# A change to a kernel

A Trainium2 kernel in Tile. Each change is traced through the code before it is run; then its result is given, and at the end why.

## The inputs

From the reference program:

~~~python
D_MODEL = 1024
BATCH = 1
SEQ = 512
DEPTH = 2
N_RET_HEADS = 4
RET_HEAD_DIM = 128
RET_WIDTH = N_RET_HEADS * RET_HEAD_DIM
POOL_WINDOWS = (2, 4, 8, 16)
POOL_GROUP_DIM = 128
POOL_WIDTH = len(POOL_WINDOWS) * POOL_GROUP_DIM
MIX_WIDTH = RET_WIDTH + POOL_WIDTH
IN_WIDTH = 4 * RET_WIDTH + POOL_WIDTH
CHUNK = 128
ROPE_BASE = 10000.0
CONV_WIDTH = 31
D_FF = -(-8 * D_MODEL // (3 * 256)) * 256
EPS = 1e-6
N_EVEN = (DEPTH + 1) // 2
N_ODD = DEPTH // 2
kernel_name = "retention_pool_conformer_hybrid"
_drawn_inputs = setup_inputs
def setup_inputs(seed: int = 0) -> dict:
    key = jax.random.key(seed)
    ks = jax.random.split(key, 24)
    f32 = jnp.float32
    def dense(k, shape, fan_in):
        return jax.random.normal(k, shape, f32) * (fan_in ** -0.5)
    def gain(k, shape):
        return 1.0 + 0.05 * jax.random.normal(k, shape, f32)
    def bias(k, shape):
        return 0.01 * jax.random.normal(k, shape, f32)
    return {
        "x": jax.random.normal(ks[0], (BATCH, SEQ, D_MODEL), f32),
        "positions": jnp.broadcast_to(jnp.arange(SEQ, dtype=jnp.int32), (BATCH, SEQ)),
        "mixer_norm_g": gain(ks[1], (DEPTH, D_MODEL)),
        "ffn_norm_g": gain(ks[2], (DEPTH, D_MODEL)),
        "final_norm_g": gain(ks[3], (D_MODEL,)),
        "ret_w_in": dense(ks[4], (N_EVEN, D_MODEL, IN_WIDTH), D_MODEL),
        "ret_norm_g": gain(ks[5], (N_EVEN, RET_WIDTH)),
        "pool_w": dense(ks[6], (N_EVEN, len(POOL_WINDOWS), POOL_GROUP_DIM, POOL_GROUP_DIM), POOL_GROUP_DIM),
        "pool_scale": gain(ks[7], (N_EVEN, POOL_WIDTH)),
        "mix_w_out": dense(ks[8], (N_EVEN, MIX_WIDTH, D_MODEL), MIX_WIDTH),
        "conv_w_pw1": dense(ks[9], (N_ODD, D_MODEL, 2 * D_MODEL), D_MODEL),
        "conv_b_pw1": bias(ks[10], (N_ODD, 2 * D_MODEL)),
        "conv_w_dw": dense(ks[11], (N_ODD, CONV_WIDTH, D_MODEL), CONV_WIDTH),
        "conv_b_dw": bias(ks[12], (N_ODD, D_MODEL)),
        "conv_ln_g": gain(ks[13], (N_ODD, D_MODEL)),
        "conv_ln_b": bias(ks[14], (N_ODD, D_MODEL)),
        "conv_w_pw2": dense(ks[15], (N_ODD, D_MODEL, D_MODEL), D_MODEL),
        "conv_b_pw2": bias(ks[16], (N_ODD, D_MODEL)),
        "ffn_w_gate": dense(ks[17], (DEPTH, D_MODEL, D_FF), D_MODEL),
        "ffn_w_up": dense(ks[18], (DEPTH, D_MODEL, D_FF), D_MODEL),
        "ffn_w_down": dense(ks[19], (DEPTH, D_FF, D_MODEL), D_FF),
    }
def setup_inputs(seed=0):
    import zlib
    import numpy as np
    out = dict(_drawn_inputs(seed))
    spreads = {}
    factors = {'ret_norm_g': 2.747,
     'conv_b_pw1': 8.0,
     'conv_b_dw': 6.593,
     'conv_ln_b': 22.095,
     'conv_b_pw2': 8.0,
     'pool_scale': 2.719,
     'conv_ln_g': 3.551}
    for name, (base, spread) in spreads.items():
        noise = np.random.default_rng([zlib.crc32(name.encode()), seed]).standard_normal(out[name].shape)
        drawn = base * np.exp(spread * noise) if base else spread * noise
        out[name] = __import__('jax').numpy.asarray(drawn.astype(out[name].dtype))
    for name, factor in factors.items():
        out[name] = (out[name] * factor).astype(out[name].dtype)
    return out
~~~

## The kernel

This version passes the check below. Parts that the changes do not touch are left out, as marked.

~~~python
import itertools
from contextlib import ExitStack
import numpy as np
import concourse.bass as bass
import concourse.tile as tile
from concourse import mybir
from concourse._compat import with_exitstack
F32 = mybir.dt.float32
F32R = mybir.dt.float32r
I32 = mybir.dt.int32
AF = mybir.ActivationFunctionType
ALU = mybir.AluOpType
PSUM = bass.MemoryType.PSUM
P = 128
D = 1024
S = 512
KT = D // P
NT = S // P
# ... lines 19 to 21 left out
FH = FT // 2
NSTD = 3
GROUPS = [range(h + i, h + j) for h in (0, FH) for i, j in ((0, 3), (3, 7), (7, 11))]
CW = 31
EPS = 1e-6
CHUNK = 2048
AHEAD = 1
WARM = 9
FULL = slice(0, S)
NDVE = 3
HALVES = (slice(0, S // 2), slice(S // 2, S))
_VEC = {}
# ... lines 34 to 36 left out
    _VEC[_n] = (_at, _c)
    _at += _c
NVEC = _at
# ... lines 40 to 48 left out
def _parts(bits, n):
# ... lines 50 to 53 left out
    rest = Fraction(num, den)
    for _ in range(n):
# ... lines 56 to 68 left out
def trunk(ctx: ExitStack, tc: tile.TileContext, a: dict):
    nc = tc.nc
    const = ctx.enter_context(tc.tile_pool(name="const", bufs=1))
    sm = ctx.enter_context(tc.tile_pool(name="sm", bufs=2))
# ... lines 73 to 77 left out
    paux = ctx.enter_context(tc.tile_pool(name="paux", bufs=2, space=PSUM))
    dr = ctx.enter_context(tc.tile_pool(name="dr", bufs=2, space=bass.MemoryType.DRAM))
    vec = const.tile([P, NVEC], F32, name="vec")
    con = const.tile([P, NCON], F32, name="con")
    vg = const.tile([P, KT], F32, name="vg")
    def V(name, i=0, n=1):
        o, _ = _VEC[name]
        return vec[:, o + i:o + i + n]
# ... lines 86 to 105 left out
    def start_load():
        i = state["started"]
        if i >= len(plan):
            return
        state["started"] += 1
        name, j, kt, c = plan[i]
        raw = wp.tile([P, CHUNK], F32, tag="wr", name=f"wr{i}", bufs=AHEAD + 1)
        if (name, c) == ("w_pw2", 512):
            for q in range(2):
                nc.sync.dma_start(raw.rearrange("p (k c) -> p k c", c=c)[:, :, 256 * q:256 * (q + 1)],
                                  a[name][q].rearrange("p (k c) -> p k c", c=256)[:, kt * j:kt * (j + 1), :])
        else:
            nc.sync.dma_start(raw[:, :kt * c], a[name][j])
        raws[i] = raw
    BESIDE = (48, 16)
    def split_tiles(i, beside=False):
        t = wp.tile([P, P + 2 * CHUNK], F32R, tag=f"w{i % 2}", name=f"w{i}", bufs=1)
        at = [P + n * CHUNK - (BESIDE[n] if beside else 0) for n in range(2)]
# ... lines 124 to 163 left out
    def feature_major(ps, wh, wl, xh, xl, cols=FULL, between={}, ks=range(KT)):
# ... lines 165 to 170 left out
    def high_first(ps, wh, wl, xh, xl, cols, ks, k0=0):
# ... lines 172 to 182 left out
        nc.scalar.activation(h, src, AF.Identity, scale=scale)
# ... lines 184 to 212 left out
        for _ in range(3):
# ... lines 214 to 220 left out
    def token_sums(acc, cols=FULL, by=1):
        ps = paux.tile([P, S], F32, tag="aux", name="ps_ms")
# ... lines 223 to 228 left out
        for t in range(n):
            at = cols.start + t * P
            nc.tensor.matmul(ps[:, t:t + 1], lhsT=acc[:, at:at + P], rhs=ones, start=True, stop=True)
        return ps[:, :n]
    def spread(v, name, out=None):
        n = v.shape[1]
        ps = paux.tile([P, S], F32, tag="aux", name=f"ps_{name}")
        for t in range(n):
            nc.tensor.matmul(ps[:, t * P:(t + 1) * P], lhsT=v[:, t:t + 1].to_broadcast([P, P]),
                             rhs=ident, start=True, stop=True)
        if out is None:
            out = wk.tile([P, n * P], F32, tag=f"bc_{name}", name=f"bc_{name}", bufs=1)
        nc.scalar.copy(out, ps[:, :n * P])
        return out
    def spread_row(v, name, tokens="(p t) -> p t"):
        row = dr.tile([S], F32, tag="row", name=f"row_{name}")
        out = wk.tile([P, S], F32, tag=f"bc_{name}", name=f"bc_{name}", bufs=1)
        nc.sync.dma_start(row.rearrange(tokens, t=NT), v)
# ... lines 247 to 250 left out
        nc.vector.tensor_scalar(v, token_sums(acc, by=NT), 0.5 / D, 0.5 * EPS, ALU.mult, ALU.add)
# ... lines 252 to 254 left out
    def pair(name):
        return pmm.tile([P, 2, S], F32, tag="mm", name=name)
    def add_residual(j, ps, gain=None, acc=None, bias=None, sign=ALU.add):
# ... lines 258 to 264 left out
        if acc is not None:
            for i in range(2):
                k = 2 * j + i
                if gain is not None:
# ... lines 269 to 273 left out
    def mixer():
        with ExitStack() as m:
            mx = m.enter_context(tc.tile_pool(name="mx", bufs=1, reuse_waits="tile"))
# ... lines 277 to 279 left out
            ang = mx.tile([P, HS], F32, tag="win", name="ang", bufs=2)
            kq = mx.tile([P, HS], F32, tag="win", name="kq", bufs=2)
# ... lines 282 to 284 left out
            pss = [pair(f"ps_qk{j}") for j in range(2)]
            raw = [wp.tile([P, CHUNK], F32, tag="wr", name=f"wr{i}", bufs=AHEAD + 1) for i in range(2)]
            ws = [split_tiles(i) for i in range(2)]
            state.update(started=2, next=2, used=2)
# ... lines 289 to 296 left out
            def w_lo(i, k, n=1):
                nc.vector.tensor_tensor(ws[i][1][:, rows(k, n)], raw[i][:, rows(k, n)],
                                        ws[i][0][:, rows(k, n)].bitcast(F32), ALU.subtract)
            def x_hi(k):
                nc.scalar.activation(xgh[k], X[:, k, :], AF.Identity, scale=vg[:, k:k + 1])
            def x_lo(k):
                nc.vector.scalar_tensor_tensor(xgl[k], X[:, k, :], vg[:, k:k + 1], xgh[k].bitcast(F32), ALU.mult,
                                               ALU.subtract)
# ... lines 305 to 309 left out
            def sq_lo(k):
                nc.vector.tensor_tensor(acc, acc, sqs.pop(k), ALU.add)
            def angle_steps():
# ... lines 313 to 316 left out
                for scale, bits, n in ((S1, 5, 10), (1.0, 12, 4)):
                    nc.vector.tensor_scalar(kq, ang, 1.0 / (TWO_PI * scale), MAGIC, ALU.mult, ALU.add)
# ... lines 319 to 321 left out
                    for c in _parts(bits, n):
                        nc.vector.scalar_tensor_tensor(ang, kq, -c * scale, ang, ALU.mult, ALU.add)
# ... lines 324 to 327 left out
            def angle(n=1):
                for _ in itertools.islice(steps, n):
                    pass
            def products(i, ks):
                feature_major(pss[i], *[t.rearrange("p (k c) -> p k c", c=256) for t in ws[i]], xgh, xgl, ks=ks)
            with tc.manual_schedule(engines={mybir.EngineType.PE, mybir.EngineType.DVE, mybir.EngineType.Activation,
# ... lines 334 to 336 left out
                nc.scalar.dma_start(vg, a["vec"][:, :KT])
# ... lines 338 to 353 left out
                for _ in range(WARM):
# ... lines 355 to 393 left out
                for i in range(2):
                    nc.scalar.copy(qk[i], pss[0][:, i, :])
                hi = split_load(1, True)
                next(hi)
# ... lines 398 to 400 left out
                for _ in hi:
                    pass
                v = sm.tile([P, NT], F32, tag="ms", name="ms")
                nc.vector.tensor_scalar(v, ps, 0.5 / D, 0.5 * EPS, ALU.mult, ALU.add)
                angle(1)
                rtok = rsqrt(v, NT, "a4", between=angle)
                angle(4)
                for _ in split_load():
                    pass
                angle(20)
            nc.sync.dma_start(vec, a["vec"])
            nc.scalar.activation(kq, ang, AF.Abs)
            nc.vector.tensor_scalar(kq, kq, -1.0, TWO_PI / 4, ALU.mult, ALU.add)
            for src in range(2):
                ps_, ts_ = slice(src * HP, (src + 1) * HP), slice(src * HS, (src + 1) * HS)
# ... lines 416 to 420 left out
            nc.vector.tensor_tensor(cosr, cosr, rb, ALU.mult)
            nc.vector.tensor_tensor(sinr, sinr, rb, ALU.mult)
            for j in range(4):
                if j > 1:
                    pss.append(pair(f"ps_qk{j}"))
                    feature_major(pss[j], *chunk("w_qk", j), xgh, xgl)
                for i in range(2):
                    q = qk[2 * j + i]
                    b = wk.tile([P, S], F32, tag="act", name="rot")
                    src = pss[j][:, i, :] if j else q
                    nc.scalar.copy(b[:HP], src[HP:])
                    nc.scalar.copy(b[HP:], src[:HP])
                    nc.vector.tensor_tensor(q, src, cosr, ALU.mult)
                    nc.vector.tensor_tensor(b, b, sinr, ALU.mult)
                    nc.vector.tensor_tensor(q, q, b, ALU.add)
# ... lines 436 to 447 left out
            def pool_group(gi, ps):
# ... lines 449 to 451 left out
                nc.vector.tensor_tensor(u[:, 16:], ps, rb, ALU.mult)
                cur, d = u, 1
                while d < w:
                    nxt = mx.tile([P, P + S], F32, tag="win", name="win", bufs=2)[:, :16 + S]
                    first = 16 - (w - 2 * d)
                    nc.vector.tensor_tensor(nxt[:, first:], cur[:, first:], cur[:, first - d:16 + S - d], ALU.add)
                    cur, d = nxt, 2 * d
                y = wk.tile([P, S], F32, tag="act", name="y")
                nc.vector.tensor_tensor(y[:, :16], cur[:, 16:32], C("invc", gi * 16, 16), ALU.mult)
                nc.vector.tensor_tensor(y[:, :16], y[:, :16], u[:, 16:32], ALU.subtract)
                nc.vector.scalar_tensor_tensor(y[:, 16:], cur[:, 32:], 1.0 / w, u[:, 32:], ALU.mult, ALU.subtract)
# ... lines 463 to 467 left out
                split_scaled(mh[4 + gi], ml[4 + gi], po, V("pool_s", gi))
            for j in range(2):
                wh, wl = chunk("w_u", j)
                ps = pair(f"ps_u{j}")
# ... lines 472 to 474 left out
            def token_major(name, evac):
                pss = [pair(f"ps_{name}{i}") for i in range(2)]
                for j in range(2):
                    wh, wl = chunk(f"w_{name}", j)
                    for t2 in range(2):
                        for k in range(4):
                            kk = 4 * j + k
                            for t in range(2):
                                o = pss[t2][:, t, :]
                                ts = slice((2 * t2 + t) * P, (2 * t2 + t + 1) * P)
                                first, last = kk == 0, kk == KT - 1
                                nc.tensor.matmul(o, lhsT=xgh[kk][:, ts], rhs=wh[:, k, :], start=first, stop=False)
                                nc.tensor.matmul(o, lhsT=xgh[kk][:, ts], rhs=wl[:, k, :], start=False, stop=False)
                                nc.tensor.matmul(o, lhsT=xgl[kk][:, ts], rhs=wh[:, k, :], start=False, stop=last)
                        if j == 1:
                            for t in range(2):
                                evac(2 * t2 + t, pss[t2][:, t, :])
            qkp, scored = {}, []
            def parts(h):
                qkp[h] = []
                for i, src in enumerate((qk[h], qk[4 + h])):
                    if h % 2 == 0:
                        h_, l_ = [xp.tile([P, S], F32R, tag=f"xgl{4 + 2 * i + n}", name=f"qk{n}_{h}") for n in range(2)]
                    elif i:
                        h_, l_ = [mx.tile([P, S], F32R, tag=t, name=f"k{t}{h}") for t in ("yh", "yl")]
                    else:
                        h_, l_ = [mx.tile([P, P + S], F32R, tag="win", name=f"q{n}_{h}", bufs=2)[:, :S] for n in range(2)]
                    split(h_, l_, src)
                    qkp[h] += [h_, l_]
            def scores(h):
                qh, ql, kh, kl = qkp.pop(h)
                sT = []
                for j in range(NT):
                    n = S - j * P
                    ps = paux.tile([P, S], F32, tag="aux", name=f"ps_s{h}{j}")
                    at = slice(j * P, (j + 1) * P)
                    if n > P:
                        mm3(ps[:, :n], kh[:, at], kl[:, at], qh[:, j * P:], ql[:, j * P:], True, True)
                    else:
                        nc.tensor.matmul(ps[:, :n], lhsT=qk[4 + h][:, at], rhs=qk[h][:, j * P:], start=True, stop=True)
                    s = mx.tile([P, n], F32, tag=f"sT{j}", name=f"sT{h}{j}", bufs=2)
                    nc.vector.tensor_tensor(s, ps[:, :n], dec[:, h, :n], ALU.mult)
# ... lines 517 to 523 left out
            pos_ = [pair(f"ps_o{i}") for i in range(2)]
# ... lines 525 to 538 left out
            for i in range(NT):
# ... lines 540 to 545 left out
                nc.vector.tensor_tensor(o3, ps.rearrange("p (h e) -> p h e", h=H),
                                        ag[:, i * H:(i + 1) * H, 0:1].to_broadcast([P, H, P]), ALU.subtract)
            var = mx.tile([P, NT * H], F32, name="var")
            nc.vector.tensor_scalar(var, ag[:, :, 1], 0.5, 0.5 * EPS, ALU.mult, ALU.add)
            rs = rsqrt(var, NT * H, "b", mx)
            for i in range(NT):
                o3 = ret[i].rearrange("p (h e) -> p h e", h=H)
                nc.vector.tensor_tensor(o3, o3, rs[:, i * H:(i + 1) * H].unsqueeze(2).to_broadcast([P, H, P]),
                                        ALU.mult)
            def gate(t, ps):
                sg = xp.tile([P, S], F32, tag=f"xgl{4 + t}", name=f"sg{t}")
                nc.scalar.activation(sg, ps, AF.Silu, scale=rtok[:, t:t + 1])
                nc.vector.tensor_tensor(ret[t], ret[t], sg, ALU.mult)
# ... lines 559 to 561 left out
            def turned(k):
# ... lines 563 to 567 left out
                split_scaled(mh[k], ml[k], pt, V("ret_g", k))
            for j2 in range(2):
                ws = [chunk("w_o", 2 * j2 + jj) for jj in range(2)]
                pss = [pair(f"ps_wo{2 * j2 + jj}") for jj in range(2)]
                for ks in ((4, 5, 6, 7), (0, 1, 2, 3)):
                    for jj in range(2):
                        wh, wl = ws[jj]
                        for k in ks:
                            for n in turns.pop((jj, k), ()):
                                turned(n)
                            for i in range(2):
                                mm3(pss[jj][:, i, :], wh[:, k, i * P:(i + 1) * P], wl[:, k, i * P:(i + 1) * P],
                                    mh[k], ml[k], k == 4, k == 3)
                for jj in range(2):
                    add_residual(2 * j2 + jj, pss[jj], lambda k: V("ffn_g", k), acc)
            return acc
    def ffn(layer, acc, gain):
        with tc.tile_pool(name=f"fx{layer}", bufs=1, reuse_waits="tile") as fx, \
                tc.tile_pool(name=f"fl{layer}", bufs=1, reuse_waits="tile") as fl, \
                tc.tile_pool(name=f"fh{layer}", bufs=1, reuse_waits="tile") as fh, \
                tc.tile_pool(name=f"fe{layer}", bufs=1, reuse_waits="tile") as fe, \
                tc.tile_pool(name=f"ff{layer}", bufs=1, reuse_waits="tile") as ff, \
# ... lines 590 to 594 left out
    def ffn_in(layer, acc, gain, fx, fl, fh, fe, ff):
        A, B = HALVES
        HS = S // 2
        Q = 4 * P
        row = {}
# ... lines 600 to 604 left out
        first = GROUPS[1][0]
        def load_gu(f):
            if NSTD <= f < FT:
                raw_g[f] = wp.tile([P, CHUNK], F32, tag="wr", name=f"wg{layer}_{f}", bufs=AHEAD + 1)
                nc.sync.dma_start(raw_g[f], a[f"w_gu{layer}"][f])
        def load_dn(s):
# ... lines 611 to 614 left out
            half, at = GROUPS[n][0] // FH, GROUPS[n][0] % FH * P
            raw_d[s] = fx.tile([P, 2, 4 * P], F32, tag="dr", name=f"dr{layer}_{s}", bufs=2)
            for i in range(2):
                nc.sync.dma_start(raw_d[s][:, i, :k], a[f"w_dn{layer}"][8 * half + 2 * j + i][:, at:at + k])
        def block(t, half, r):
            return t.rearrange("p (h k r c) -> p h k r c", h=2, k=4, r=2)[:, half, :, r, :]
        def plain_parts(f):
            raw = raw_g[f].rearrange("p (k r c) -> p k r c", k=8, r=2)
            for at, k in ((slice(0, 8), slice(0, 2 * Q)), (slice(4, 8), slice(2 * Q, 3 * Q))):
                yield raw[:, at, 0 if k.start == 0 else 1, :], k
        def three(ap):
            return ap.rearrange("p (k c) -> p k c", c=P)
        def plain_hi(f):
            if f >= FT:
                return
            if f % 2 == NSTD % 2:
                t = [q.tile([P, 3 * Q], F32R, tag=g, name=f"{g}{layer}_{f}") for q, g in ((fe, "eh"), (ff, "el"))]
# ... lines 632 to 636 left out
        def plain_lo(f):
            if f < FT:
                h, l = plain[f]
                for raw, c in plain_parts(f):
                    nc.vector.tensor_tensor(three(l[:, c]), raw, three(h[:, c].bitcast(F32)), ALU.subtract)
        def add_up(f):
            if f < FT:
                a11, a21, a12, a22 = [block(raw_g[f], half, r) for half in range(2) for r in range(2)]
                for o, i in ((a22, a21), (a21, a11), (a11, a22), (a12, a11)):
                    nc.vector.tensor_tensor(o, o, i, ALU.add)
# ... lines 647 to 653 left out
        def sums_lo(f):
            if f < FT:
                h, l = sums[f]
                nc.vector.tensor_tensor(l, raw_g[f], h.bitcast(F32), ALU.subtract)
        def dn_tiles(s):
            if s in dn or s >= len(steps):
                return
            late = s >= FT - first and (s - FT + first) % 2 == 0
# ... lines 662 to 674 left out
        def dn_lo(s):
            if s < len(steps):
                h, l = [dn_part(x, s) for x in dn[s]]
                nc.vector.tensor_tensor(l, dn_part(raw_d[s].rearrange("p i c -> p (i c)"), s), h.bitcast(F32),
                                        ALU.subtract)
# ... lines 680 to 686 left out
        def scaled(k):
            xg[k] = wk.tile([P, 4, HS], F32, tag="gu", name=f"xg{k}")
            for i in range(2):
                nc.scalar.activation(xg[k][:, 2 * i:2 * i + 2, :], X[:, k + 4 * i, :].rearrange("p (h t) -> p h t", h=2),
                                     AF.Identity, scale=V("ffn_g", 8 * layer + k + 4 * i))
        def combined(k):
            g, r = xg[k], fx.tile([P, 3, HS], F32, tag="xr", name=f"xr{k}")
            b12, b21, b22 = [g[:, i, :] for i in (1, 2, 3)]
            nc.vector.tensor_tensor(r[:, 0:3:2, :], g[:, 0:4:3, :], b12.unsqueeze(1).to_broadcast([P, 2, HS]),
                                    ALU.subtract)
            nc.vector.scalar_tensor_tensor(r[:, 1, :], r[:, 0, :], -1.0, b22, ALU.mult, ALU.subtract)
            if k % 2 == 0:
                t4.append(fx.tile([P, 2, HS], F32, tag="hl", name=f"t4_{k}", bufs=8))
            nc.vector.scalar_tensor_tensor(t4[k // 2][:, k % 2, :], r[:, 1, :], -1.0, b21, ALU.mult, ALU.subtract)
            th[k] = fh.tile([P, 3 * HS], F32R, tag=f"th{k}", name=f"th{layer}_{k}")
            tl[k] = fl.tile([P, 3 * HS], F32R, tag=f"tl{k}", name=f"tl{layer}_{k}")
            xr[k] = r.rearrange("p b t -> p (b t)")
            nc.scalar.copy(th[k], xr[k])
        def combined_lo(k):
            nc.vector.tensor_tensor(tl[k], xr[k], th[k].bitcast(F32), ALU.subtract)
# ... lines 707 to 709 left out
        def product(out, w, xs, first):
            h, l = w
            for k in range(4):
                xh, xl = xs(k)
                for n, (u, v) in enumerate(((h, xh), (h, xl), (l, xh))):
                    nc.tensor.matmul(out, lhsT=u[:, k, :], rhs=v, start=first and k == 0 and n == 0,
                                     stop=k == 3 and n == 2, skip_group_check=True)
# ... lines 717 to 725 left out
        def store_hidden(f, s, t, sign=None):
            if sign is None:
                nc.vector.tensor_tensor(s, s, t, ALU.mult)
            else:
                nc.vector.scalar_tensor_tensor(s, s, sign, t, ALU.mult, ALU.mult)
            hh[f] = fx.tile([P, S], F32R, tag="hh", name=f"hh{f}", bufs=8)
            hl[f] = fx.tile([P, S], F32R, tag="hl", name=f"hl{f}", bufs=8)
            nc.scalar.copy(hh[f], s)
            return lambda: nc.vector.tensor_tensor(hl[f], s, hh[f].bitcast(F32), ALU.subtract)
        def hidden(f, ps):
            t = wk.tile([P, 2, S], F32, tag="gu", name="gu")
            s = wk.tile([P, S], F32, tag="act", name="act")
            nc.vector.tensor_tensor(t, ps, both(row["rb"]), ALU.mult)
            nc.scalar.activation(s, t[:, 0, :], AF.Silu)
            yield
            rest = store_hidden(f, s, t[:, 1, :], -1.0)
            yield
            rest()
            yield
        def down(ps, s, i, ks, cols=FULL, out=None):
# ... lines 746 to 748 left out
            for k in ks:
                mm3(ps[:, i, cols] if out is None else out, wh[:, k, :], wl[:, k, :], hh[g[k]][:, cols],
                    hl[g[k]][:, cols], k == 0, k == len(g) - 1)
        def piece(s):
            ps = pair(f"ps_dn{s}")
# ... lines 754 to 756 left out
        def add_piece(s, ps, *args):
            add_residual(steps[s][1], ps, *args, sign=ALU.subtract)
        def cycle(f, before, between={}):
            step = lambda n: between.get(n, lambda: None)()
            s = f - first
            x, y = [pair(f"ps_{n}{f}")[:, 0, :HS] for n in "xy"]
# ... lines 763 to 766 left out
            rb = row["rb"]
# ... lines 768 to 784 left out
            nc.vector.tensor_tensor(g[:, 0, A], z, sn[0][:, 0, :], ALU.add)
            product(x, sum_of(f, 3), part(2), False)
            nc.scalar.copy(sn[1][:, 1, :], x)
            nc.vector.tensor_tensor(g[:, 1, B], sn[1][:, 1, :], sn[1][:, 0, :], ALU.add)
# ... lines 789 to 791 left out
            nc.vector.tensor_tensor(g[:, 0, B], y, sn[0][:, 1, :], ALU.add)
            sums_hi(f + 1, 2)
            nc.vector.tensor_tensor(g[:, 0, :], g[:, 0, :], rb, ALU.mult)
            nc.vector.tensor_tensor(g[:, 1, B], g[:, 1, B], rb[:, B], ALU.mult)
            sums_hi(f + 1, 4)
            product(x, plain_of(f, 2), whole(0, B), False)
            nc.vector.tensor_tensor(g[:, 1, A], x, rb[:, A], ALU.mult)
# ... lines 799 to 808 left out
        ps = [pair("ps_gu0")]
# ... lines 810 to 821 left out
        row["rb"] = spread_row(inv_rms(acc), "rms")
# ... lines 823 to 825 left out
        next(load)
# ... lines 827 to 829 left out
        for _ in load:
            pass
        ps.append(pair("ps_gu1"))
# ... lines 833 to 837 left out
        next(h0)
# ... lines 839 to 841 left out
        next(h1)
        next(h0)
        sums_lo(f0)
        next(h1)
        next(h0)
        next(h1)
        w = chunk(f"w_gu{layer}", 2, 0)
        load_gu(f0 + 1)
        ps.append(pair("ps_gu2"))
# ... lines 851 to 854 left out
        before = lambda: None
        between = {0: lambda: (plain_hi(f0 + 1), next(h2)), 2: lambda: next(h2), 3: lambda: next(h2)}
        for f in range(NSTD, FT):
            before = cycle(f, before, between if f == f0 else {})
        s0 = 4 * last
        ps = piece(s0 - 1)
        before()
        weights(s0)
        before = lambda: add_piece(s0 - 1, ps)
        nacc = new_acc()
        if gain is None:
            finish(s0, before, steps, nacc, weights, piece, add_piece, down)
            return nacc
        for j in range(4):
# ... lines 869 to 873 left out
            if j == 2:
                for _ in split_load(2):
                    pass
# ... lines 877 to 879 left out
    def finish(s0, before, steps, acc, weights, piece, add_piece, down):
        A, B = HALVES
        HS = S // 2
        pts, stats = {}, {}
# ... lines 884 to 887 left out
        def add_squares(sq, cols):
            nc.vector.tensor_tensor(acc[:, cols], acc[:, cols], sq, ALU.add)
        def gains(ks, cols):
            for k in ks:
                nc.scalar.activation(X[:, k, cols], X[:, k, cols], AF.Identity, scale=V("fin_g", k))
# ... lines 893 to 896 left out
        def tail_add(ps, s, cols, tiles=(0, 1)):
            j = 2 * steps[s][1]
            x = X[:, j + tiles[0]:j + tiles[-1] + 1, cols]
            nc.vector.tensor_tensor(x, x, ps[:, tiles[0]:tiles[-1] + 1, :], ALU.subtract)
        def turn(t, ks):
            if t not in pts:
                pts[t] = pair(f"ps_x{t}")
            for k in ks:
                nc.tensor.transpose(pts[t][:, k // 4, k % 4 * P:(k % 4 + 1) * P], X[:, k, t * P:(t + 1) * P], ident)
        def sums(cols, parts, first=True, last=True):
            if first:
                stats[cols.start] = paux.tile([P, S], F32, tag="aux", name="ps_fs")
            for t in range(2):
                for n, src in enumerate(parts):
                    nc.tensor.matmul(stats[cols.start][:, t:t + 1], lhsT=src[:, t * P:(t + 1) * P], rhs=ones,
                                     start=first and n == 0 and t == 0, stop=last and n == len(parts) - 1, skip_group_check=True)
        def row_rsqrt(cols):
            v = sm.tile([P, 2], F32, tag="ms2", name="ms")
            nc.vector.tensor_scalar(v, stats[cols.start][:, :2], 0.5 / D, 0.5 * EPS, ALU.mult, ALU.add)
            return rsqrt(v, 2, "a2")
        def scale_row(t, i, r, vector):
            o = wk.tile([P, S], F32, tag=("act", "gu")[vector], name="o")
            src, r = pts[t][:, i, :], r[:, t % 2:t % 2 + 1]
            if vector:
                nc.vector.tensor_scalar_mul(o, src, r)
            else:
                nc.scalar.mul(o, src, r)
            nc.sync.dma_start(a["out"][t * P:(t + 1) * P, i * S:(i + 1) * S], o)
        pss = [piece(s0)]
        before()
        weights(s0 + 1)
        pss.append(piece(s0 + 1))
        add_piece(s0, pss[0])
# ... lines 930 to 932 left out
        add_squares(squared(1, FULL), FULL)
        pa = bank(pair("ps_ta")[:, 0, :])
        half_piece(pa, s0 + 2, 0, A)
        half_piece(pa, s0 + 2, 1, A)
        add_piece(s0 + 1, pss[1])
        add_squares(squared(2, FULL), FULL)
        sq = squared(3, FULL)
        tail_add(pa, s0 + 2, A)
        add_squares(sq, FULL)
        for k in (4, 5):
            add_squares(squared(k, A), A)
        gains((0, 1), FULL)
# ... lines 945 to 949 left out
        pb = bank(pair("ps_tb")[:, 0, :])
        half_piece(pb, s0 + 2, 0, B)
        half_piece(pb, s0 + 2, 1, B)
        gains((2, 3), FULL)
# ... lines 954 to 963 left out
        turn(1, range(8))
        for x in sq:
            add_squares(x, B)
        sq6 = squared(6, B)
        gains((6,), B)
        half_piece(pd[1], s0 + 3, 1, B)
        for i in range(2):
            scale_row(0, i, ra, False)
        scale_row(1, 0, ra, True)
        tail_add(pd[1], s0 + 3, B, (1,))
        sq7 = squared(7, B)
        gains((7,), B)
        scale_row(1, 1, ra, True)
        sums(B, [acc[:, B], sq6], last=False)
        turn(2, range(4))
        sums(B, [sq7], first=False)
        turn(2, range(4, 7))
        turn(3, range(7))
        turn(2, (7,))
        turn(3, (7,))
        rb = row_rsqrt(B)
        for i in range(2):
            scale_row(2, i, rb, False)
            scale_row(3, i, rb, True)
    def conv(acc):
        with ExitStack() as m:
            cx = m.enter_context(tc.tile_pool(name="cx", bufs=1, reuse_waits="tile"))
            cw = m.enter_context(tc.tile_pool(name="cw", bufs=2, reuse_waits="tile"))
            W = CW + S
            HS = S // 2
            d = cx.tile([P, KT, S], F32, name="d")
            zf = [cx.tile([P, 4 * S], F32, tag=f"zl{i}", name=f"zf{i}") for i in range(2)]
            zls = [None] * KT
            zh = cx.tile([P, KT, S], F32R, name="zh")
            dsum = new_acc()
# ... lines 999 to 1004 stand in the diff
                    us[j] = zf[0][:, :W] if j == 2 else cw.tile([P, W], F32, tag="uv" if j < 2 else "u", name=f"u{j}")
                    nc.vector.memset(us[j][:, :CW], 0.0)
                t = wk.tile([P, 2, n], F32, tag="gu", name="gu")
                s = wk.tile([P, n], F32, tag="act", name="act")
                nc.vector.tensor_tensor(t, ps[:, :, cols], rb[:, cols].unsqueeze(1).to_broadcast([P, 2, n]), ALU.mult)
                nc.scalar.activation(s, t[:, 1, :], AF.Sigmoid, bias=V("b_pw1", 8 + j))
                between()
                for _ in load:
# ... lines 1013 to 1026 stand in the diff
                    dgs[j] = cw.tile([P, 4, 8, 32], F32, tag="dg", name=f"dg{j}")
                else:
                    t, at = {5: (0, 1024), 6: (1, 0), 7: (1, 1024)}[j]
                    dgs[j] = zf[t][:, at:at + 1024].rearrange("p (i g c) -> p i g c", i=4, g=8)
                nc.gpsimd.tensor_tensor(
# ... lines 1032 to 1049 stand in the diff
            def bias_tile(j, ps):
                nc.scalar.activation(d[:, j, :], ps, AF.Identity, bias=V("b_dw", j))
            def second_sums(j, cols):
                sq = s2 if j == PV[0] else wk.tile([P, cols.stop - cols.start], F32, tag="sq", name="sqc")
                nc.scalar.activation(sq, d[:, j, cols], AF.Square)
                def add():
                    if j != PV[0]:
                        nc.vector.tensor_tensor(s2[:, cols], s2[:, cols], sq, ALU.add)
# ... lines 1058 to 1064 stand in the diff
            def two(ap):
                return ap.unsqueeze(1).to_broadcast([P, 2, HS])
            def stats(cols):
                p1, p2 = token_sums(s1, cols), token_sums(s2, cols)
                mean = sm.tile([P, 2], F32, tag="lm", name="mean", bufs=1)
                var = sm.tile([P, 2], F32, tag="lv", name="var", bufs=1)
                t = sm.tile([P, 2], F32, tag="lt", name="msq", bufs=1)
                nc.vector.tensor_scalar_mul(mean, p1, 1.0 / D)
                nc.vector.tensor_scalar(var, p2, 0.5 / D, 0.5 * EPS, ALU.mult, ALU.add)
                nc.vector.scalar_tensor_tensor(t, mean, 0.5, mean, ALU.mult, ALU.mult)
                nc.vector.tensor_tensor(var, var, t, ALU.subtract)
                return mean, rsqrt(var, 2, "a2")
            def centre(j, cols):
                dj = d[:, j:j + 2, cols]
                nc.vector.tensor_tensor(dj, dj, two(mus[:, cols]), ALU.subtract)
            def swish(j, cols):
                dj = d[:, j:j + 2, cols]
                nc.vector.tensor_tensor(dj, dj, two(lrs[:, cols]), ALU.mult)
                for i in (j, j + 1):
                    nc.scalar.activation(d[:, i, cols], d[:, i, cols], AF.Silu, scale=V("ln_g", i), bias=V("ln_b", i))
            def z_hi(j, cols):
                nc.scalar.copy(zh[:, j:j + 2, cols], d[:, j:j + 2, cols])
            def z_lo(j, cols):
                if zls[j] is None:
                    t = cx.tile([P, 4, S], F32R, tag=f"zl{j // 4}", name=f"zl{j // 4}")
                    zls[j:j + 4] = [t[:, k, :] for k in range(4)]
                    zl[j // 4] = t
                nc.vector.tensor_tensor(zl[j // 4][:, j % 4:j % 4 + 2, cols], d[:, j:j + 2, cols], zh[:, j:j + 2, cols].bitcast(F32),
                                        ALU.subtract)
            row = {}
            def pivot_sum():
                nc.vector.tensor_tensor(dsum, d[:, PV[0], :], d[:, PV[1], :], ALU.add)
                row["sum"] = token_sums(dsum)
            def pivot_mean():
                row["piv"] = sm.tile([P, NT], F32, tag="lp", name="piv", bufs=1)
                nc.vector.tensor_scalar_mul(row["piv"], row["sum"], 1.0 / (2 * P))
            def into_sums(j, between=lambda: None):
                dj = d[:, j, :]
                nc.vector.tensor_tensor(dj, dj, piv, ALU.subtract)
                if j not in PV:
                    nc.vector.tensor_tensor(s1, s1, dj, ALU.add)
                rest = second_sums(j, FULL)
                between()
                rest()
            order = [0] * 12 + [1, 0] * 4 + [1, 0, 1, 0] + [2, 0] * 13 + [2, 1] * 18 + [1] * 7
            taps = iter([(j, order[:n].count(j)) for n, j in enumerate(order)])
            def some_taps(n):
                for j, q in itertools.islice(taps, n):
                    o, src = d[:, j, :], us[j][:, 1 + q:1 + q + S]
                    if q == 0:
                        nc.vector.tensor_scalar(o, src, V("dwc", CW * j), V("b_dw", j), ALU.mult, ALU.add)
                    else:
                        nc.vector.scalar_tensor_tensor(o, src, V("dwc", CW * j + q), o, ALU.mult, ALU.add)
            A, B = HALVES
            zhs = [zh[:, k, :] for k in range(KT)]
            zl = {}
            def note(name, f, *args):
                row[name] = f(*args)
            def split_next(pieces=1):
                for _ in split_load(pieces):
                    pass
            def split_rest():
                i = state["next"]
                state["next"] += 1
                name, j, kt, c = plan[i]
                raw = raws.pop(i)
                wh, wl = split_tiles(i, (name, j) in halved)
                ready[(name, j)] = [x.rearrange("p (k c) -> p k c", c=c) for x in (wh, wl)]
                for at in (slice(0, CHUNK // 2), slice(CHUNK // 2, CHUNK)):
                    nc.scalar.copy(wh[:, at], raw[:, at])
                    nc.scalar.mul(wl[:, at], wh[:, at].bitcast(F32), -1.0)
                    nc.gpsimd.dma_start(wl[:, at], raw[:, at], accum_op=ALU.add)
                    yield
            def two_taps():
                some_taps(2)
            def proj(j, between={}):
                pss[j] = pair(f"ps_pw{j}")
                feature_major(pss[j], *chunk("w_pw1", j, 0), xgh, xgl, between=between)
            def out_proj(w, j, cols):
                for i, q in enumerate((q0, q1)):
                    c = slice(2 * P * i, 2 * P * (i + 1))
                    high_first(q, w[0][:, :, c], w[1][:, :, c], zhs, zls, cols, range(j, j + 2), j // 4 * 4)
            pss = {}
            for j in range(NDVE, KT):
                diagonals(j)
            with tc.manual_schedule(engines={mybir.EngineType.PE, mybir.EngineType.DVE, mybir.EngineType.Activation,
                                             mybir.EngineType.SP}):
                start_load()
                split_next()
                start_load()
                start_load()
                proj(0, {7: lambda: note("r", inv_rms, acc)})
                for _ in split_rest():
                    pass
                rb = spread_row(row["r"], "rms")
                proj(1)
                start_load()
                gated(0, pss[0], FULL)
                some_taps(9)
                rest = split_rest()
                next(rest)
                proj(2)
                some_taps(1)
                gated(1, pss[1], FULL, two_taps, rest)
                start_load()
                some_taps(9)
                rest = split_rest()
                next(rest)
                proj(3)
                some_taps(1)
                gated(2, pss[2], FULL, two_taps, rest)
                start_load()
                some_taps(9)
                rest = split_rest()
                next(rest)
                proj(4)
                some_taps(1)
                gated(3, pss[3], FULL, two_taps, rest)
                to_rows(3, FULL)
                start_load()
                some_taps(9)
                rest = split_rest()
                next(rest)
                proj(5)
# ... lines 1189 to 1241 stand in the diff
                rest = pivot_tile(6, c6, B, True)
                swish(2, A)
                z_hi(2, A)
                z_lo(0, A)
                rest()
                centre(4, A)
                swish(4, A)
                z_hi(4, A)
                z_lo(2, A)
                rest = pivot_tile(7, c7, B, True)
                centre(6, A)
                rest()
                swish(6, A)
                z_hi(6, A)
                w0 = chunk("w_pw2", 0, 0)
                w1 = chunk("w_pw2", 1, 0)
                q0, q1 = [pair(f"ps_p2{j}") for j in range(2)]
                out_proj(w0, 0, A)
                out_proj(w0, 2, A)
                z_lo(4, A)
                note("B", stats, B)
                out_proj(w1, 4, A)
                spread(row["B"][0], "mu", mus[:, B])
                spread(row["B"][1], "lrs", lrs[:, B])
                z_lo(6, A)
                out_proj(w1, 6, A)
                centre(0, B)
                swish(0, B)
                z_hi(0, B)
                centre(2, B)
                swish(2, B)
                z_hi(2, B)
                centre(4, B)
                z_lo(0, B)
                swish(4, B)
                z_hi(4, B)
                centre(6, B)
                z_lo(2, B)
                swish(6, B)
                z_hi(6, B)
                z_lo(4, B)
                z_lo(6, B)
                for w, j in ((w0, 0), (w0, 2), (w1, 4), (w1, 6)):
                    out_proj(w, j, B)
                split_next(4)
            nacc = new_acc()
            for j in range(4):
                ps = (q0, q1)[j] if j < 2 else pair(f"ps_p2{j}")
                if j >= 2:
                    feature_major(ps, *chunk("w_pw2", j, 0 if j == 2 else AHEAD), zhs, zls)
                add_residual(j, ps, lambda k: V("ffn_g", 8 + k), nacc, bias=lambda k: V("b_pw2", k))
            return nacc
    acc = mixer()
    acc = ffn(0, acc, lambda k: V("mix_g", 8 + k))
    acc = conv(acc)
    acc = ffn(1, acc, None)
def _chunks(w, cols, kt=None):
    K, M = w.shape
    kt = K // P if kt is None else kt
# ... lines 1301 to 1308 left out
def _constants():
# ... lines 1310 to 1319 left out
    for g, w in enumerate((2, 4, 8, 16)):
# ... lines 1321 to 1326 left out
def kernel(**inputs):
# ... lines 1328 to 1332 left out
    dw = np.zeros((32, D), np.float32)
    dw[1:] = g["conv_w_dw"][0]
    dw = dw.reshape(8, 4, KT, 4, 32).transpose(1, 4, 2, 3, 0).reshape(P, 256)
    order = np.arange(D).reshape(KT, P)
    order[NDVE:] = order[NDVE:].reshape(-1, 4, 32).transpose(0, 2, 1).reshape(-1, P)
    order = np.concatenate([order.reshape(-1), D + order.reshape(-1)])
    pw1 = g["conv_w_pw1"][0][:, order]
    vec = np.concatenate(
        [_cols(g["mixer_norm_g"]), _cols(g["ffn_norm_g"]), _cols(g["final_norm_g"]), _cols(g["ret_norm_g"]),
         _cols(g["pool_scale"]), _cols(g["conv_b_pw1"][0][order]), _cols(g["conv_b_dw"]), _cols(g["conv_ln_g"]),
         _cols(g["conv_ln_b"]), _cols(g["conv_b_pw2"]), dw,
         *(g["conv_w_dw"][0][:, j * P:(j + 1) * P].T for j in range(NDVE))], axis=1)
    ins = {
        "xT": g["x"][0].T, "pos": g["positions"][0], "vec": vec, "con": con, "dec": dec,
# ... lines 1347 to 1356 left out
    for name, v in ins.items():
        v = np.ascontiguousarray(v)
        arrays[f"in_{name}"] = v
        args[name] = nc.dram_tensor(f"in_{name}", v.shape, mybir.dt.from_np(v.dtype), kind="ExternalInput").ap()
    args["out"] = nc.dram_tensor("out_0", (S, D), F32, kind="ExternalOutput").ap()
# ... lines 1362 to 1365 left out
~~~

## The check

Each version is built for the chip and then run in the instruction-level simulator with its race detector on. The run must end, and the outputs must be finite and agree with the reference within bounds. A version can fail by a data race, a semaphore race, a deadlock, NaN or inf, wrong values, a read of memory that it has not written, or a refusal by the build. The simulator fills memory that was never written with NaN and refuses most reads of bytes that still belong to an earlier tile. Tile gives a tile its slot at its first write; tiles of one tag take their slots in the order in which the code first writes them, while other ready work may be reordered; a deadlock over slots is found when the kernel is built. The race detector takes semaphore waits and drains, with what follows from them, as order. Queue order serves between TensorE's matmuls and transposes, except in the row-tile case below; on another engine it does not order a compute instruction's write after an earlier compute instruction's read, whatever the distance. It also counts as data races, when nothing orders them, two engines on one PSUM bank and 32-partition quadrant, reads included; two matmuls from different row tiles of one tiling mode into one bank and quadrant; and two Pool instructions in which different Q7 cores both read or both write the same 16 partitions, the cores being counted from each operand's start partition. A wait on an engine's compute instruction covers its earlier compute instructions. Most reads of SBUF or PSUM bytes last written under another tensor's name are refused, padding included.

## Change 1, to the kernel above

~~~diff
--- before.py
+++ after.py
@@ -999,6 +999,7 @@
             mus = cx.tile([P, S], F32, name="mus")
             lrs = cx.tile([P, S], F32, name="lrs")
             us, Rs, dgs = {}, {}, {}
+            dws = {}
             def gated(j, ps, cols, between=lambda: None, load=()):
                 n = cols.stop - cols.start
                 if j not in us:
@@ -1013,14 +1014,14 @@
                     pass
                 nc.vector.scalar_tensor_tensor(us[j][:, CW + cols.start:CW + cols.stop], t[:, 0, :], V("b_pw1", j), s,
                                                ALU.add, ALU.mult)
-            def to_rows(j, cols):
+            def to_rows(j, cols, other=()):
                 if j not in Rs:
                     Rs[j] = (cw.tile([P, 4, 28 + S], F32, tag="R", name=f"R{j}") if j != 5 else
                              zh.rearrange("p k t -> p (k t)")[:, :4 * (28 + S)].bitcast(F32)
                              .rearrange("p (i t) -> p i t", i=4))
                 lo, hi = cols.start + 28 if cols.start else 0, cols.stop + 28
                 for q in range(4):
-                    nc.sync.dma_start(Rs[j][32 * q:32 * q + 32, :, lo:hi],
+                    (nc.scalar if q in other else nc.sync).dma_start(Rs[j][32 * q:32 * q + 32, :, lo:hi],
                                       us[j][:, q + lo:q + hi])
             def diagonals(j):
                 if j < 5:
@@ -1032,18 +1033,30 @@
                     dgs[j].rearrange("p i g c -> p (i g) c"),
                     V("dw", 32 * j, 32).unsqueeze(2).to_broadcast([P, 32, 32]),
                     C("mask32").unsqueeze(1).to_broadcast([P, 32, 32]), ALU.mult)
-            def conv_tile(j, cols, between={}, ps=None):
+            def conv_tile(j, cols, between={}, ps=None, groups=range(8)):
                 ps = ps if ps is not None else paux.tile([P, S], F32, tag="aux", name=f"ps_c{j}")
                 n = cols.stop - cols.start
-                for g in range(8):
+                first = 1 if j in SHARED else 0
+                for g in groups:
                     if g in between:
                         between[g]()
+                    if g < first:
+                        continue
                     for i in range(4):
                         nc.tensor.matmul(ps[32 * i:32 * i + 32, :n], lhsT=dgs[j][:, i, g, :],
                                          rhs=Rs[j][:, i, 4 * g + cols.start:4 * g + cols.stop],
-                                         start=g == 0, stop=g == 7, skip_group_check=True)
+                                         start=g == first, stop=g == 7, skip_group_check=True)
                 return ps[:, :n]
+            def shared_taps(j, qs=range(3)):
+                for q in qs:
+                    w, src = dws[j][:, q:q + 1], us[j][:, 1 + q:1 + q + S]
+                    if q == 0:
+                        nc.vector.scalar_tensor_tensor(d[:, j, :], src, w, piv, ALU.mult, ALU.subtract)
+                    else:
+                        nc.vector.scalar_tensor_tensor(d[:, j, :], src, w, d[:, j, :], ALU.mult, ALU.add)
             PV = (0, NDVE)
+            SHARED = (4, 5, 6, 7)
+            SPLIT = 4
             s1 = dsum
             s2 = cx.tile([P, S], F32, name="s2")
             piv = mus
@@ -1058,7 +1071,10 @@
                 return add
             def pivot_tile(j, ps, cols, later=False):
                 dj = d[:, j, cols]
-                nc.vector.scalar_tensor_tensor(dj, ps, V("b_dw", j), piv[:, cols], ALU.add, ALU.subtract)
+                if j in SHARED:
+                    nc.vector.scalar_tensor_tensor(dj, ps, V("b_dw", j), dj, ALU.add, ALU.add)
+                else:
+                    nc.vector.scalar_tensor_tensor(dj, ps, V("b_dw", j), piv[:, cols], ALU.add, ALU.subtract)
                 nc.vector.tensor_tensor(s1[:, cols], s1[:, cols], dj, ALU.add)
                 rest = second_sums(j, cols)
                 return rest if later else rest()
@@ -1189,53 +1205,73 @@
                 some_taps(1)
                 gated(4, pss[4], FULL, two_taps, rest)
                 to_rows(4, FULL)
+                dw3 = cw.tile([P, 3 * len(SHARED)], F32, tag="dw3", name="dw3", bufs=1)
+                for n, j in enumerate(SHARED):
+                    dws[j] = dw3[:, 3 * n:3 * n + 3]
+                    at = _VEC["dw"][0] + 32 * j
+                    for q in range(3):
+                        nc.gpsimd.dma_start(dws[j][:, q:q + 1],
+                                            a["vec"][32 * (q + 1):32 * (q + 2), at:at + 32]
+                                            .rearrange("c (i g) -> c i g", g=8)[:, :, 0:1])
                 start_load()
                 some_taps(9)
-                rest = split_rest()
-                next(rest)
                 c3 = conv_tile(3, FULL)
                 some_taps(1)
-                gated(5, pss[5], FULL, two_taps, rest)
+                gated(5, pss[5], FULL, two_taps)
                 start_load()
                 to_rows(5, FULL)
+                for _ in split_rest():
+                    pass
                 bias_tile(3, c3)
-                some_taps(14)
+                some_taps(18)
                 proj(6)
-                rest = split_rest()
-                next(rest)
                 pivot_sum()
                 some_taps(1)
                 pivot_mean()
-                gated(6, pss[6], FULL, two_taps, rest)
+                gated(6, pss[6], FULL, two_taps)
                 to_rows(6, FULL)
-                c4 = conv_tile(4, FULL, {5: lambda: spread(row["piv"], "mu", piv)})
-                some_taps(4)
+                for _ in split_rest():
+                    pass
+                c4 = conv_tile(4, FULL, {4: lambda: spread(row["piv"], "mu", piv)})
+                some_taps(6)
                 nc.vector.scalar_tensor_tensor(s1, piv, -2.0, dsum, ALU.mult, ALU.add)
                 for i in PV:
                     into_sums(i, two_taps)
                 proj(7)
-                some_taps(8)
-                into_sums(2)
-                c5 = conv_tile(5, FULL)
-                gated(7, pss[7], FULL)
-                to_rows(7, A)
-                start_load()
-                to_rows(7, B)
+                into_sums(2, two_taps)
+                shared_taps(4, (0,))
+                some_taps(1)
+                shared_taps(4, (1,))
+                some_taps(1)
+                shared_taps(4, (2,))
+                some_taps(NDVE * CW)
+                pivot_tile(4, c4, FULL)
+                shared_taps(5)
+                into_sums(1)
+                p5 = pair("ps_c5")
+                c5 = conv_tile(5, A, ps=p5[:, 0, :])
+                for cols in HALVES:
+                    gated(7, pss[7], cols)
+                    to_rows(7, cols, (1, 3) if cols is A else ())
+                    if cols is A:
+                        start_load()
                 nc.scalar.activation(warm, warm, AF.Silu)
-                some_taps(NDVE * CW)
-                into_sums(1)
-                pivot_tile(4, c4, FULL)
+                shared_taps(6)
                 p6, p7 = [pair(f"ps_c{j}") for j in (6, 7)]
                 c6 = conv_tile(6, A, ps=p6[:, 0, :])
-                pivot_tile(5, c5, FULL)
+                pivot_tile(5, c5, A)
+                shared_taps(7)
+                c5 = conv_tile(5, B, ps=p5[:, 1, :], groups=range(SPLIT))
+                pivot_tile(6, c6, A)
                 c7 = conv_tile(7, A, ps=p7[:, 0, :])
-                pivot_tile(6, c6, A)
                 pivot_tile(7, c7, A)
                 for _ in split_rest():
                     pass
-                c6 = conv_tile(6, B, ps=p6[:, 1, :], between={3: lambda: note("A", stats, A), 7: lambda: spread(row["A"][0], "mu", mus[:, A])})
+                conv_tile(5, B, ps=p5[:, 1, :], groups=range(SPLIT, 8))
+                pivot_tile(5, c5, B)
+                c6 = conv_tile(6, B, ps=p6[:, 1, :], between={2: lambda: note("A", stats, A), 6: lambda: spread(row["A"][0], "mu", mus[:, A])})
+                c7 = conv_tile(7, B, ps=p7[:, 1, :], between={2: lambda: spread(row["A"][1], "lrs", lrs[:, A])})
                 centre(0, A)
-                c7 = conv_tile(7, B, ps=p7[:, 1, :], between={2: lambda: spread(row["A"][1], "lrs", lrs[:, A])})
                 swish(0, A)
                 z_hi(0, A)
                 centre(2, A)
~~~

### Trace

1. Hunks in order.
 - `dws = {}` holds per-tile weight views.
 - `to_rows` gains `other`, which moves some row DMAs to the ACT queue.
 - `conv_tile` gains `groups` and skips g=0 for `SHARED`.
 - New `shared_taps` reads `us[j]`, `dws[j]` and `piv`, and writes `d[:, j, :]` on VectorE.
 - `SHARED = (4, 5, 6, 7)` and `SPLIT = 4` are set.
 - `pivot_tile` adds `dj` for shared tiles instead of subtracting `piv`.
 - The schedule gains tile `dw3` with 12 Pool DMAs, moves `split_rest`, `shared_taps` and `into_sums`, and puts c5 in a PSUM pair `ps_c5`.

2. `other` in `to_rows`. The loop sends q=1 and q=3 of tile 7, half A, through `nc.scalar`. The four destinations `Rs[7][32*q:32*q + 32, ...]` are disjoint in partitions, and each DMA reads `us[7]`. Half A takes lo=0, hi=284, so q=3 reads u columns 3..286. Columns 0..30 come from the memset and 31..286 from `gated(7, ..., A)`. All of them are written before the DMA.

3. Tap arithmetic of `conv_tile`. `dw[1:] = g["conv_w_dw"][0]` leaves index 0 zero, so group g=0 with q=0..3 holds a zero and taps 0, 1, 2. Skipping it leaves 28 taps and moves the start flag to g=1 (`start=g == first`). `shared_taps` takes q=0..2 with `us[j][:, 1 + q:1 + q + S]`. The matmul row block q' reads u at t+4g+q', which for g=0, q'=q+1 is t+q+1. The columns agree. For c5 half B, `range(4)` starts at g=1 and `range(4, 8)` stops at g=7, and between the two calls the PE writes only other banks (`p7`). One accumulation group is therefore formed.

4. Who writes `dws` before `shared_taps`? The Pool DMAs take `a["vec"][32 * (q + 1):32 * (q + 2), at:at + 32]` as [32, 4, 1] into 128 partitions of one column. All twelve columns of `dw3` are filled (n=0..3, q=0..2). The order is c outer, i inner, so partition 4c+i gets the weight of channel 32i+c.

5. Does that partition order match `d`? The host code sets `order[NDVE:].reshape(-1, 4, 32).transpose(0, 2, 1)`, so `us[j]` for j≥3 holds channel 32i+c at partition 4c+i, and `dws` matches `us`. The convolution output goes to `ps[32 * i:32 * i + 32, :n]`, with weights from `transpose(1, 4, 2, 3, 0)`, so row 32i+c is channel 32i+c. `b_dw` is in that natural order too. `shared_taps` writes channel 32i+c into `d` row 4c+i, and `pivot_tile` then adds natural row r to it. For c=1, i=0, row 4 receives three taps of channel 1 and the rest of channel 4. Three of 31 taps are misplaced in four of eight tiles, which gives finite, clearly wrong values if the run gets that far.

6. Buffer lifetime of `us[4]`. The allocation is `us[j] = zf[0][:, :W] if j == 2 else cw.tile([P, W], F32, tag="uv" if j < 2 else "u", name=f"u{j}")`, and `cw` has `bufs=2`. Under tag "u" the first writes run u3, u4, u5, u6, u7. The slots are u3→0, u4→1, u5→0, u6→1, u7→0. So the first write of u6 needs u4 released, and u4's release depends on every accessor of u4.

7. Accessors of u4 before the change: its memset and gating write, and the four row DMAs of `to_rows(4, FULL)`. All stand before `gated(6, ...)`, so the old order closed. After the change, `shared_taps(4, (0,))`, `(1,)` and `(2,)` also read `us[4][:, 1 + q:1 + q + S]`.

8. Where do those reads stand? The order is `gated(6, pss[6], FULL, two_taps)`, `to_rows(6, FULL)`, `split_rest`, `c4 = conv_tile(4, ...)`, `proj(7)`, `into_sums(2, two_taps)`, then `shared_taps(4, (0,))`. The first write of u6 is `nc.vector.memset(us[j][:, :CW], 0.0)` inside `gated(6)`. Both it and the `shared_taps` reads are VectorE instructions, and the block is `tc.manual_schedule` with DVE among its engines, so VectorE keeps the written order. The memset waits for u4's release, which waits for reads queued behind that memset on the same engine. No other engine can break the cycle.

9. Could a third "u" slot exist? The call passes no `bufs`, and only j<2 and j=2 go elsewhere. The same test for tile 5: `shared_taps(5)` comes before `gated(7, ...)`, whose u7 takes slot 0 from u5, so that pair closes. `shared_taps(6)` and `(7)` have no later u tile. Only tile 4 is caught.

10. Moved `split_rest`. The start_load after `gated(5)` may now wait for a raw "wr" tile whose split stands later in the text. The waiter is on SP while the split runs on ACT and Pool DMA, and ACT's earlier work at that point is the sigmoid of `gated(5)`, which needs nothing from the blocked SP entries. No cycle follows from the printed lines; the plan's item numbers are left out.

11. PSUM tags. c4 and the `mu` spread occupy the two aux slots after c3 and the sum row are read. c4 is read by `pivot_tile(4, c4, FULL)` before `note("A", stats, A)` asks for aux. The pmm slot count is left out. With three pairs, p7 would take `pss[7]`'s slot after `gated(7)` on both halves, which stands earlier. In `p5`, half A lies in one bank and half B in the other, so VectorE's read of A and TensorE's write of B do not share a bank.

12. Ranking. The slot cycle on u4/u6 holds on every schedule that keeps VectorE's order, and it is met when the kernel is built. The channel mix-up of step 5 would show only at the output comparison, after a completed run. The forecast is a deadlock over the "u" slots, with wrong values as what would follow otherwise.

Verdict before the run: it deadlocks (chance of passing: 2 in 100).

### Result

The version deadlocked.

~~~text
DeadlockException: Deadlock detected!
Tile u6_5667 (needed by I-5668, InstMemset from kernel.py::1007) is waiting for a slot of tag 'u' of pool 'cw' (bufs=2); all of that tag's slots are held by u4_5491, u5_5567.
If the tiles on a line above must be live at the same time, raise bufs= for their tag or give some of them another tag.
  line 1398, in kernel: with tile.TileContext(nc) as tc:
~~~

## Trying a fix

Steps 6 to 8 found it: the I-5668 memset of u6_5667 waits in tag 'u', bufs=2, while u4_5491, u5_5567 hold both slots. Slot 0 of "uv" is free after tap 50. Step 5's channel mix-up is mended too, by keeping us, dws and d in natural order.

~~~diff
--- before.py
+++ after.py
@@ -1004,5 +1004,5 @@
                 n = cols.stop - cols.start
                 if j not in us:
-                    us[j] = zf[0][:, :W] if j == 2 else cw.tile([P, W], F32, tag="uv" if j < 2 else "u", name=f"u{j}")
+                    us[j] = zf[0][:, :W] if j == 2 else cw.tile([P, W], F32, tag="uv" if j in (0, 1, 6) else "u", name=f"u{j}")
                     nc.vector.memset(us[j][:, :CW], 0.0)
                 t = wk.tile([P, 2, n], F32, tag="gu", name="gu")
@@ -1022,6 +1022,7 @@
                 lo, hi = cols.start + 28 if cols.start else 0, cols.stop + 28
                 for q in range(4):
-                    (nc.scalar if q in other else nc.sync).dma_start(Rs[j][32 * q:32 * q + 32, :, lo:hi],
-                                      us[j][:, q + lo:q + hi])
+                    for i in range(4):
+                        (nc.scalar if q in other else nc.sync).dma_start(Rs[j][32 * q:32 * q + 32, i, lo:hi],
+                                                                         us[j][32 * i:32 * i + 32, q + lo:q + hi])
             def diagonals(j):
                 if j < 5:
@@ -1213,5 +1214,5 @@
                         nc.gpsimd.dma_start(dws[j][:, q:q + 1],
                                             a["vec"][32 * (q + 1):32 * (q + 2), at:at + 32]
-                                            .rearrange("c (i g) -> c i g", g=8)[:, :, 0:1])
+                                            .rearrange("c (i g) -> i c g", g=8)[:, :, 0:1])
                 start_load()
                 some_taps(9)
@@ -1371,5 +1372,4 @@
     dw = dw.reshape(8, 4, KT, 4, 32).transpose(1, 4, 2, 3, 0).reshape(P, 256)
     order = np.arange(D).reshape(KT, P)
-    order[NDVE:] = order[NDVE:].reshape(-1, 4, 32).transpose(0, 2, 1).reshape(-1, P)
     order = np.concatenate([order.reshape(-1), D + order.reshape(-1)])
     pw1 = g["conv_w_pw1"][0][:, order]
~~~

Before gated(6), 79 taps are issued, so u0's 31 are done and u6 can take its slot. Then u7 takes u4's slot, after shared_taps(4). No tile is added. With natural order, row 32i+c means one channel in us, dws, the bias and d. The new risks are four times as many row DMAs with their waits, and the reordered DRAM view. Chance of passing: 77 in 100.

The patched version passed the check.

The run confirms that the cycle over the u slots is gone and that the outputs agree; the patched version was not run on a chip. The patch cures the fault and keeps all of `shared_taps`. It gives up the interleaved order of `us`, tile 3 included, and the four-DMA form of `to_rows`. The slot could also have been supplied by `bufs=3` on tag "u", if space allows; no run tried that. No run tested the order hunks alone, so step 5 is not proven by one.

## Why change 1 failed

The rule comes from the code and the message: a tile's slot is released after its last accessor, so a first write must not wait for an accessor that stands behind it on an engine kept in written order. Before the change, the printed readers of u4 and u5 were the row DMAs of `to_rows(4, FULL)` and `to_rows(5, FULL)`, all written ahead of the memset in `gated(6)`.

On a chip. The build stops while the instructions are being ordered, so no program exists and nothing reaches a chip.

The trace in hindsight. Steps 6 to 8 decided it.

Steps 6 and 8 are too narrow in "needs u4 released" and "The memset waits for u4's release". The message lists both tiles as holders, so a release of either would have served.

Step 9 is false in "Only tile 4 is caught": `shared_taps(5)` also stands after `gated(6)`, so u5 is held behind the same memset.

Step 10 and the "three pairs" of step 11 rested on left-out lines. The patched version keeps both the moved `split_rest` and `ps_c5`, and it builds and passes.

Step 1 is loose where it lists `shared_taps` among the things the schedule moves: those calls are new in this change.

To carry over. When a change adds a later read of a tile from a rotating tag, list the first writes of that tag that stand before the read. For each of them, check that at least one of the tag's slots is free or can be released by work that does not wait behind that first write, whether through the written order of its engine or through a dependency.
